# A change to a kernel

A Trainium2 kernel in raw Bass. Each change is traced through the code before it is run; then its result is given, and at the end why.

## The inputs

From the reference program:

~~~python
D_MODEL = 1024
BATCH = 1
SEQ = 256
DEPTH = 4
DEC_BATCH = 8
DEC_SEQ = 1
PAST_LEN = 256
PAGE_SIZE = 128
N_MIXERS = 3
N_LAYERS_A = (DEPTH + 2) // 3
N_LAYERS_B = (DEPTH + 1) // 3
N_LAYERS_C = DEPTH // 3
EPS = 1e-6
A_CHUNK = 128
A_HALF = 3 * D_MODEL
A_GROUPS = 8
A_GROUP_DIM = A_HALF // A_GROUPS
GLA_HEADS = 4
GLA_DK = D_MODEL // 2 // GLA_HEADS
GLA_DV = D_MODEL // GLA_HEADS
GLA_GATE_RANK = 16
GLA_GATE_NORM = 16.0
GLA_CHUNK = 64
GLA_PROJ = 2 * GLA_HEADS * GLA_DK + 2 * GLA_HEADS * GLA_DV + GLA_GATE_RANK
MOBA_HEADS = 16
MOBA_DH = D_MODEL // MOBA_HEADS
MOBA_BLOCK = 256
MOBA_TOPK = 3
MOBA_QBLK = 8
REL_BUCKETS = 32
REL_MAX_DIST = 128
D_FF = -(-8 * D_MODEL // (3 * 256)) * 256
kernel_name = "interleaved_sgu_gla_moba_decoder_step"
~~~

The reference program's inputs, by name, type and shape:

~~~text
x_prompt: float32 [1, 256, 1024]
x_sample: float32 [8, 1, 1024]
cache_k: float32 [1, 20, 128, 16, 64]
cache_v: float32 [1, 20, 128, 16, 64]
page_table: int32 [8, 2]
state_gla: float32 [1, 8, 4, 128, 256]
norm_mix: float32 [4, 1024]
norm_ffn: float32 [4, 1024]
norm_final: float32 [1024]
w_in_a: float32 [2, 1024, 6144]
ln_a_g: float32 [2, 3072]
ln_a_b: float32 [2, 3072]
w_s_a: float32 [2, 8, 128, 128]
b_s_a: float32 [2, 8, 128]
w_out_a: float32 [2, 3072, 1024]
w_in_b: float32 [1, 1024, 3088]
w_gate_b: float32 [1, 16, 512]
b_gate_b: float32 [1, 512]
gn_b: float32 [1, 256]
w_out_b: float32 [1, 1024, 1024]
w_in_c: float32 [1, 1024, 3072]
w_out_c: float32 [1, 1024, 1024]
rel_bias: float32 [32, 16]
w_up: float32 [4, 1024, 5632]
w_down: float32 [4, 2816, 1024]
~~~

## The kernel

This version passes the check below. Parts that the changes do not touch are left out, as marked.

~~~python
from contextlib import ExitStack
import concourse.bass as bass
from concourse import mybir
import numpy as np
F32 = mybir.dt.float32
F32R = mybir.dt.float32r
I32 = mybir.dt.int32
ALU = mybir.AluOpType
ACT = mybir.ActivationFunctionType
AX = mybir.AxisListType
P = 128
D = 1024
DC = D // P
SEQ = 256
NSAMP = 8
TOK = SEQ + NSAMP
# ... lines 17 to 19 left out
HALF = 3 * D
# ... lines 21 to 23 left out
GH, DK, DV = 4, 128, 256
# ... lines 25 to 28 left out
MH, DH = 16, 64
NPAGES = 2
NPOOL = NSAMP * NPAGES * 5 // 4
BUCKETS = 32
MAXDIST = 128
STRIP = 3 * P - 1
NEG = -1e30
FAR = 3e38
DFF = 2816
FC = DFF // P
KC = 8
PW = 256
# ... lines 41 to 47 stand in the diff
def need(eng, sem, value):
    if not isinstance(value, int) or value > 0:
        eng.wait_ge(sem, value)
def run_loop(eng, start, end, body, peel=False):
# ... lines 52 to 67 left out
        self.sem, self.names, self.at = sem, names, 0
        self.number = {n: k + 1 for k, n in enumerate(names)}
        assert len(self.number) == len(names)
    def did(self, instruction, name):
        assert self.names[self.at] == name, (self.names[self.at], name)
        self.at += 1
        instruction.then_inc(self.sem, 1)
    def wait(self, eng, name):
        eng.wait_ge(self.sem, self.number[name])
def make_plan():
    now = dict(piece=0, tile=0, norm=0, func=0, turn=0, act=0)
    phases = {}
    def add(name, **count):
# ... lines 81 to 98 left out
def build(nc, A):
    ph = make_plan()
    with ExitStack() as ctx:
        def sem(name):
            return ctx.enter_context(nc.semaphore(name))
        allps = ctx.enter_context(nc.psum_tensor("banks", [P, 8, 512], F32))
        ps = [allps[:, b, :] for b in range(8)]
# ... lines 106 to 108 left out
        def sb(name, shape, dt=F32):
            size = int(np.prod(shape[1:])) * 4
            start_of[name] = top[0]
            top[0] += -(-size // 32) * 32
            return nc.alloc_sbuf_tensor_at(name, shape, dt, offset=start_of[name])
        def over(name, host, offset, shape, dt=F32):
            start_of[name] = start_of[host] + offset
            return nc.alloc_sbuf_tensor_at(name, shape, dt, offset=start_of[host] + offset)
# ... lines 117 to 120 left out
        xh = sb("xh", [P, DC, TOK], F32R)
        xl = sb("xl", [P, DC, TOK], F32R)
        tbuf = sb("tbuf", [P, BANKS, TOK])
        gbuf = sb("gbuf", [P, BANKS, TOK])
# ... lines 125 to 130 left out
        ones = sb("ones", [P, SEQ])
        ident = sb("ident", [P, P])
        halves = sb("halves", [P, 2])
        own = sb("own", [P, NSAMP])
        head_of = sb("head_of", [P, MH])
# ... lines 136 to 141 stand in the diff
        moments = sb("moments", [P, NBLK, 2])
        lnstd = sb("lnstd", [P, NBLK])
        lninv = sb("lninv", [P, NBLK])
        lnshift = sb("lnshift", [P, NBLK])
        small = sb("small", [P, 16])
# ... lines 147 to 152 stand in the diff
        vt = sb("vt", [P, NBLK, HALF])
        vts = sb("vts", [NSAMP, HALF])
        assert top[0] <= 229344, top[0]
        TAIL = DC * TOK * 4
# ... lines 157 to 187 left out
        ea = over("ea", "vt", 35968, [P, GH, NSAMP])
# ... lines 189 to 193 left out
        v_scratch = nc.dram_tensor("sample_values", [NSAMP, D], F32)
# ... lines 195 to 212 left out
        o_raw = over("o_raw", "actl", 5696, [P, DC, NSAMP])
        strip = over("strip", "acth", TAIL, [P, MH, 2 * P])
# ... lines 215 to 221 stand in the diff
        rows = over("rows", "gs", 2048, [MH, STRIP + 1])
        of_past = over("of_past", "sqsum", 0, [BUCKETS, SEQ + 1])
        sc = over("sc", "sq", 0, [P, NPAGES, P])
# ... lines 225 to 234 stand in the diff
        scratch = nc.dram_tensor("bias_by_distance", [MH, STRIP + 1], F32)
        raw_landed = [sem(f"raw_landed{s}") for s in range(SLOTS)]
        w_hi = sem("w_hi")
        w_lo = sem("w_lo")
        mm_done = sem("mm_done")
        tile_made = sem("tile_made")
        bank_read = sem("bank_read")
# ... lines 242 to 250 left out
        turned = sem("turned")
        unturned = sem("unturned")
# ... lines 253 to 287 left out
        stored = sem("stored")
        state_landed = [sem(f"state_landed{s}") for s in range(4)]
        state_stored = [sem(f"state_stored{s}") for s in range(4)]
        mask_landed = sem("mask_landed")
# ... lines 292 to 300 stand in the diff
        rinv_t_done = sem("rinv_t_done")
        v_read = sem("v_read")
        scratch_landed = sem("scratch_landed")
        strip_landed = sem("strip_landed")
# ... lines 305 to 313 left out
        def store(eng, out, src):
            eng.dma_start(out, src).then_inc(stored, 16)
            STORES.append(1)
# ... lines 317 to 334 left out
        def stream(sp, name):
            pieces, step, n = pieces_of(name)
            base, per = ph[name]["piece"], len(pieces)
            def body(i, shift, between=None):
                for t, (w, c, k, col) in enumerate(pieces):
                    need(sp, w_lo, 2 * per * i + 2 * (base + t - SLOTS + 1))
                    at = i * step + (col + shift)
                    columns = slice(at, at + PW) if isinstance(at, int) else bass.ds(at, PW)
                    sp.dma_start(raw[:, t % SLOTS, 0:k, :], w[:, c:c + k, columns])\
                        .then_inc(raw_landed[t % SLOTS], 16)
                    if between is not None:
                        between(sp, per * i + t)
            if name[0] == "out" and name[1] % 3:
                if name[1] == 1:
                    body(0, 0, lambda sp, n: sp_raw_states(sp, 3 * DC // 2 + n))
# ... lines 350 to 358 stand in the diff
            elif name == ("up", 1):
                for i in range(n):
# ... lines 361 to 378 left out
        def split_lo(dve, number, slot, half, k):
            dve.wait_ge(w_hi, number)
            side = slice(half * P, half * P + P)
            dve.tensor_tensor(wlo[:, slot, 0:k, side], raw[:, slot, 0:k, side],
                              whi[:, slot, 0:k, side].bitcast(F32), ALU.subtract)\
                .then_inc(w_lo, 1)
        def split_next(eng, name, i, t, half, last=False):
# ... lines 386 to 436 left out
            p0, t0 = at["piece"], at["tile"]
# ... lines 438 to 442 left out
            def body(i, first):
                for t in range(2):
                    for half in range(2):
                        pe.wait_ge(w_lo, 4 * i + (2 * (p0 + t) + half + 1))
                        j = 2 * t + half
                        need(pe, bank_read, t0 + 4 * i + j - BANKS + 1)
                        if first and new_norm is not None and j == 0:
                            for c in range(DC):
                                pe.wait_ge(xl_done, DC * new_norm + c + 1)
                                mm = tile_mms(pe, ps[j], t, half, [c], xh, xl, 0, DC)
                        else:
                            mm = tile_mms(pe, ps[j], t, half, range(KC), xh, xl, 0, DC)
                        mm.then_inc(mm_done, 1)
                        if first and new_norm is not None and j == 0:
                            sum_squares(pe, new_norm)
                        if turns_from is not None and not (first and j == 0):
                            turn(i, j - 1)
# ... lines 460 to 468 left out
            def body(i, first):
                for t, (_, c0, k, _) in enumerate(pieces):
                    panel = t // (per // 2)
                    for half in range(2):
                        pe.wait_ge(w_lo, 2 * per * i + (2 * (at["piece"] + t) + half + 1))
                        j = 2 * panel + half
                        if c0 == 0:
                            need(pe, bank_read, at["tile"] + 4 * i + j - BANKS + 1)
                        if first and panel == 0 and half == 0:
                            for c in range(k):
                                pe.wait_ge(al_done, acts["act"] + c0 + c + 1)
                                mm = tile_mms(pe, ps[j], t % SLOTS, half, [c], acth, actl, c0, depth)
                        else:
                            mm = tile_mms(pe, ps[j], t % SLOTS, half, range(k), acth, actl, c0, depth)
                        mm.then_inc(mm_done, 1)
                        if name == ("out", 1):
                            pe_state(pe, 4 * i + j)
# ... lines 486 to 518 left out
            def body(i, last):
                for t in range(per):
                    for half in range(2):
                        whole = t % (per // 2) == per // 2 - 1
                        j = 2 * (t // (per // 2)) + half
                        if whole:
                            new_chunk_vector(dve, 4 * i + j, j, (mm_done, mm_value(name, i, j)), True)
                            if norm is None:
                                scaled_chunk(dve, 4 * i + j)
                        if half == 0:
                            split_next(dve, name, i, t, half, last)
                        if whole and norm is not None:
                            new_chunk_lo(dve, norm, gain_of(name), 4 * i + j)
                        if half == 1:
                            split_next(dve, name, i, t, half, last)
# ... lines 534 to 538 left out
            def body(i, last):
                for t in range(per):
                    for half in range(2):
                        if half == 0:
                            split_next(act, name, i, t, half, last)
                        if t % (per // 2) == per // 2 - 1:
                            m = 4 * i + 2 * (t // (per // 2)) + half
                            if has_norm(name):
                                new_chunk_scalar(act, gain_of(name), m, at["tile"] + m)
                            else:
                                act.wait_ge(bank_read, at["tile"] + m + 1)
                                act.activation(x_sq[:, m, :], x[:, m, :], ACT.Square).then_inc(x_sq_done, 1)
                            if has_norm(name) and at["norm"] in SQUARED:
                                act.activation(x_sq[:, m, :], x[:, m, :], ACT.Square).then_inc(x_sq_done, 1)
                        if half == 1:
                            split_next(act, name, i, t, half, last)
                        if name == ("out", 1):
                            scalar_state(act, m)
# ... lines 557 to 567 left out
            def body(m, first):
                pool.wait_ge(bank_read, m + (for_tiles + 1))
                pool.tensor_tensor(sq[:, :], chunk(x, m), chunk(x, m), ALU.mult)\
                    .then_inc(sq_done, 1)
                pool.wait_ge(sq_done, 2 * m + (base + 2))
                pool.tensor_tensor(sqsum[:, :], sqsum[:, :], sq[:, :], ALU.add).then_inc(sq_done, 1)
                pool.wait_ge(sq_done, 2 * m + (base + 3))
# ... lines 575 to 742 left out
        VS_GROUPS = 5
# ... lines 744 to 753 left out
            pool.wait_ge(tile_made, 1) if layer == 0 else pool.wait_ge(mm_done, 2 * at["piece"])
# ... lines 755 to 977 left out
        def scalar_sgu(act, layer):
            s = sgu_number(layer)
            at, acts = ph[("in", layer)], ph[("mix", layer)]
            def finish_turn(m):
                act.wait_ge(turned, at["turn"] + m + 1)
                act.activation(prompt_cols(vt, m),
                               TURN[m % 2][:, 0:SEQ].rearrange("p (b t) -> p b t", b=NBLK), ACT.Copy)\
                    .then_inc(unturned, 2)
            def high(c):
# ... lines 987 to 989 left out
                    act.wait_ge(shift_done, HC * (s + 1))
# ... lines 991 to 997 stand in the diff
                p, half, j = at["piece"] + i // 2, i % 2, i % BANKS
# ... lines 999 to 1003 left out
                if i == HC + 4:
                    sgu_v.wait(act, ("var", s))
                    sgu_s.did(act.activation(vs_std[:, :], vs_var[:, :], ACT.Sqrt, scale=1.0 / HALF,
                                             bias=eps[:, :]), ("std", s))
                split_hi(act, 16 * (p // 2 + 2), 2 * p + half + 1, i // 2 % SLOTS, half, KC)
                act.wait_ge(bank_read, at["tile"] + i + 1)
                if i < HC:
                    need(act, turned, at["turn"] + i - BANKS + 1)
                    act.activation(vs[:, :, i], tbuf[:, j, SEQ:TOK], ACT.Gelu).then_inc(vs_done, 1)
# ... lines 1013 to 1030 left out
                if HC + 2 <= i < HC + 2 + 2 * LN_STEPS:
# ... lines 1032 to 1036 left out
                    act.activation(v, v, ACT.Identity, scale=lninv[:, b:b + 1],
                                   bias=lnshift[:, b:b + 1]).then_inc(ln_scaled, 1)
# ... lines 1039 to 1158 left out
            p0, t0, w = IN1["piece"], IN1["tile"], gla_v.wait
# ... lines 1160 to 1460 left out
            p0, t0 = IN1["piece"], IN1["tile"]
# ... lines 1462 to 1605 left out
        def sp_samples(sp, piece):
# ... lines 1607 to 1619 left out
            if piece == 2 * NSAMP + 8:
                for slot in range(4):
                    sp.wait_ge(state_stored[slot], 32)
# ... lines 1623 to 1658 stand in the diff
            turn, group = (n - NPG) // 4, (n - NPG) % 4
            return NPAGES * (2 * group + turn // NPAGES) + turn % NPAGES
        def load_page(eng, n):
            page = page_of(n)
            cache = A["cache_k"] if n < NPG else A["cache_v"]
# ... lines 1664 to 1670 stand in the diff
        def pool_moba(pool):
            pool.wait_ge(mm_done, 2 * IN2["piece"])
            pool.wait_ge(ss_done, IN2["norm"])
            for b in range(NSAMP):
                pool.dma_start(relb[:, b, :], A["rel_bias"]).then_inc(bias_landed, 16)
            pool.dma_start(of_strip[:, 0:STRIP], A["c_of_strip"]).then_inc(bias_landed, 16)
            pool.dma_start(of_past[:, :], A["c_of_past"]).then_inc(bias_landed, 16)
            moba_v.wait(pool, "rowneg")
            pool.dma_start(scratch.ap()[:, 0:STRIP], rows[:, 0:STRIP]).then_inc(scratch_landed, 16)
            pool.wait_ge(scratch_landed, 16)
# ... lines 1681 to 1692 stand in the diff
                sp.wait_ge(al_done, ph[("mix", 1)]["act"] + DC)
                for n in range(4):
                    load_page(sp, n)
            if piece == 2:
                sp.wait_ge(mm_done, 2 * IN2["piece"])
                for n in range(4, PAGE_SLOTS):
                    load_page(sp, n)
            if piece >= 8:
                for n in (2 * piece - 8, 2 * piece - 7):
                    sp.wait_ge(keys_multiplied, n - PAGE_SLOTS + 1)
                    load_page(sp, n)
        def sp_pages(sp, first, last):
# ... lines 1705 to 1720 stand in the diff
                q, out = q0 + m - DC, TURN2[m % 2]
                if m < 2 * DC:
                    pe.wait_ge(bank_read, t0 + m + 1)
# ... lines 1724 to 1739 stand in the diff
                        mm = tile_mms(pe, ps[j], slot, half, [c], xh, xl, 0, DC)
                else:
                    mm = tile_mms(pe, ps[j], slot, half, range(KC), xh, xl, 0, DC)
                mm.then_inc(mm_done, 1)
                if i == 0:
                    sum_squares(pe, new_norm)
                if i == 2:
                    pe.wait_ge(rinv_done, IN2["norm"])
# ... lines 1748 to 1752 left out
                if i == 4:
                    pe_rows(pe)
# ... lines 1755 to 1761 stand in the diff
                if i in SPREAD_AT:
                    b = SPREAD_AT[i]
# ... lines 1764 to 1766 left out
                    for e in range(2):
                        mm = pe.matmul(QB[:, e, :], sel[:, b, :], vts[:, e * 512:(e + 1) * 512], start=True,
                                       stop=True, skip_group_check=True)
# ... lines 1770 to 1776 stand in the diff
            for i in range(3 * DC):
                p, half, slot, j = p0 + i // 2, i % 2, i // 2 % SLOTS, i % BANKS
                if i < 2 * DC:
                    dve.wait_ge(mm_done, 2 * p0 + i + 1)
                    if i < DC:
                        dve.scalar_tensor_tensor(out=feat[:, i, :], in0=ps[j][:, 0:TOK], scalar=DH ** -0.5,
                                                 in1=rinv[:, :], op0=ALU.mult, op1=ALU.mult)\
                            .then_inc(bank_read, 1)
# ... lines 1785 to 1795 stand in the diff
            dve.wait_ge(q_ready, b + 1)
            dve.tensor_tensor(prod[:, n % 2, :], page_slot(n), q_row[:, b % 2, :], ALU.mult)\
                .then_inc(keys_multiplied, 1)
            dve.wait_ge(keys_multiplied, n + 1)
            dve.tensor_reduce(sc[:, n % NPAGES, b * MH:(b + 1) * MH], prod[:, n % 2, :]
                              .rearrange("p (h d) -> p h d", h=MH), AX.X, ALU.add)\
                .then_inc(keys_summed, 1)
        def scalar_heads(act):
            p0, q0, t0 = IN2["piece"], IN2["turn"], IN2["tile"]
            def finish_turn(m):
                act.wait_ge(turned, q0 + m - DC + 1)
                bank, side = TURN2[m % 2], slice(m * P, (m + 1) * P)
                if m < 2 * DC:
                    act.activation(vt[:, :, side], bank[:, 0:SEQ].rearrange("p (b t) -> p b t", b=NBLK),
                                   ACT.Copy).then_inc(unturned, 1)
                    act.activation(vts[:, side], bank[0:NSAMP, SEQ:SEQ + P], ACT.Copy).then_inc(unturned, 1)
                    return
                for b in range(NBLK):
                    mm = act.activation(vt[:, b, side], bank[:, b * P:(b + 1) * P], ACT.Copy,
                                        scale=rinv_t[:, b:b + 1])
                mm.then_inc(unturned, 1)
                act.activation(vts[:, side], bank[0:NSAMP, SEQ:SEQ + P], ACT.Copy,
                               scale=rinv_t[0:NSAMP, NBLK:NBLK + 1]).then_inc(unturned, 1)
            scalar_rms(act, IN2["norm"] - 1)
            for i in range(3 * DC):
                p, half, slot = p0 + i // 2, i % 2, i // 2 % SLOTS
# ... lines 1822 to 1828 left out
                if i == 4:
                    act.activation(sel[:, :, :], ident[0:NSAMP, 0:NSAMP].unsqueeze(2)
                                   .broadcast_to([NSAMP, NSAMP, P]), ACT.Copy).then_inc(sel_made, 1)
                if i == DC:
                    for e in range(2):
                        act.wait_ge(q_turned, 4 * e + 4)
# ... lines 1835 to 1844 stand in the diff
                    act.wait_ge(q_spread, b + 1)
                    need(act, keys_multiplied, NPAGES * (b - 1))
                    act.activation(q_row[:, b % 2, :], QB.rearrange("p e d -> p (e d)"), ACT.Copy)\
# ... lines 1848 to 1876 stand in the diff
                        pe.matmul(ACC[:, e, :], new_p[:, :],
                                  vts[:, 2 * D + e * 512:2 * D + (e + 1) * 512], start=True,
                                  stop=False, skip_group_check=True)
                for e in range(2):
                    for g in range(4):
# ... lines 1882 to 1908 stand in the diff
                    did(mm, "sct")
                if k == MP:
# ... lines 1911 to 1915 left out
                if 1 <= k <= MP:
# ... lines 1917 to 1920 left out
                    for e in range(2):
                        for t in range(3):
# ... lines 1923 to 1928 stand in the diff
                    if g:
                        wv(pe, f"lo{g - 1}")
                    for e in range(2):
# ... lines 1932 to 1936 left out
                        pe.matmul(OB[r, P:SEQ], v[0], pr[:, 0:P], start=True, stop=False,
                                  skip_group_check=True)
# ... lines 1939 to 1941 left out
                if k == 2:
                    wv(pe, "spn")
                    for pg in range(NPAGES):
                        mm = pe.transpose(MISC[:, pg * P:(pg + 1) * P],
                                          slog[:, pg * P:(pg + 1) * P], ident[:, :])
# ... lines 1947 to 1969 stand in the diff
                    did(dve.reciprocal(softs[:, i, 2, :, :], softs[:, i, 1, :, :]), f"ri{g}")
                    moba_v.wait(dve, f"ri{g}")
                    for n, (lo, hi) in enumerate(BLOCKS):
# ... lines 1973 to 1994 stand in the diff
                if k == 2:
                    ws(dve, "sex")
                    did(dve.reciprocal(small[:, 2:3], small[:, 1:2]), "sri")
                    moba_v.wait(dve, "sri")
                    did(dve.tensor_scalar(slog[:, :], slog[:, :], small[:, 2:3], None, ALU.mult),
                        "spn")
                    moba_v.wait(dve, "spn")
# ... lines 2002 to 2005 left out
                    did(dve.tensor_copy(new_p[:, :], MISC[0:NSAMP, 384:512]), "np")
                if 3 <= k < MP + 2:
                    c = k - 3
# ... lines 2009 to 2014 stand in the diff
                                          ACC[:, :, :].rearrange("p e (h d) -> p (e h) d", d=DH),
                                          head_of[:, :].unsqueeze(2).broadcast_to([P, MH, DH]), ALU.mult),
                        "ext")
            dve.wait_ge(ah_done, M0["act"] + DC)
            dve.tensor_tensor(actl[:, 0:DC, SEQ:TOK], MISC[:, 0:DC * NSAMP]
                              .rearrange("p (c b) -> p c b", c=DC),
                              acth[:, 0:DC, SEQ:TOK].bitcast(F32), ALU.subtract).then_inc(al_done, DC - 1)
            ws(dve, f"hi{DC - 1}")
            dve.tensor_tensor(actl[:, DC - 1, 0:SEQ], OB, acth[:, DC - 1, 0:SEQ].bitcast(F32),
# ... lines 2024 to 2030 stand in the diff
                                   .rearrange("p (c b) -> p c b", c=DC), ACT.Copy).then_inc(ah_done, DC)
                if k >= 3:
# ... lines 2033 to 2047 stand in the diff
                    if g >= 2:
                        wt(act, f"o{g - 2}")
                    did(act.activation(prob_t[:, g % 2, :, :], TB[:, :, 0:3 * P], ACT.Copy), f"pt{g}")
                if k == 1:
                    wv(act, "smx")
                    did(act.activation(slog[:, :], slog[:, :], ACT.Exp, bias=small[:, 0:1],
                                       accum_out=small[:, 1:2]), "sex")
# ... lines 2055 to 2063 left out
        def _(sp):
# ... lines 2065 to 2070 left out
        def _(pool):
# ... lines 2072 to 2172 left out
    arrays, A = {}, {}
# ... lines 2174 to 2176 left out
        A[name] = nc.dram_tensor(f"in_{name}", a.shape, mybir.dt.from_np(a.dtype),
                                 kind="ExternalInput").ap()
    for name, shape in _OUTS:
        A[name] = nc.dram_tensor(f"out_{name}", shape, F32, kind="ExternalOutput").ap()
# ... lines 2181 to 2183 left out
~~~

## The check

Each version is built for the chip and then run in the instruction-level simulator with its race detector on. The run must end, and the outputs must be finite and agree with the reference within bounds. A version can fail by a data race, a semaphore race, a deadlock, NaN or inf, wrong values, a read of memory that it has not written, or a refusal by the build. The simulator fills memory that was never written with NaN and refuses most reads of bytes that still belong to an earlier tile.

## Change 1, to the kernel above

~~~diff
--- before.py
+++ after.py
@@ -41,7 +41,7 @@
 SLOTS = 2
 BANKS = 4
 COLS = 78
-STORED = 5
+STORED = 4
 PAGE_SLOTS = 8
 NORM_STEPS = 4
 SQ_STEPS = 2 * DC + 1
@@ -136,6 +136,7 @@
         cols = sb("cols", [P, COLS])
         w_rank = sb("w_rank", [P, DC, RANK])
         w_gate = sb("w_gate", [RANK, GH * DK])
+        sb("sel_rest", [P, 3 * P])
         table = sb("table", [1, NSAMP * NPAGES], I32)
         lncols = sb("lncols", [P, 4 * HC])
         stats = sb("stats", [P, NBLK, 6, 6])
@@ -147,6 +148,7 @@
         eps = sb("eps", [P, 1])
         softs = sb("softs", [P, 2, 3, NBLK, 2])
         rinv_t = sb("rinv_t", [P, NBLK + 1])
+        sbias = sb("sbias", [P, SEQ + 1])
         acth = sb("acth", [P, HC, TOK], F32R)
         actl = sb("actl", [P, HC, TOK], F32R)
         feat = sb("feat", [P, HC, TOK])
@@ -215,7 +217,7 @@
         tail_pages = over("tail_pages", "actl", TAIL, [P, 4, D])
         feat_pages = over("feat_pages", "feat", 2 * TAIL, [P, 2, D])
         q_row = over("q_row", "acth", 0, [P, 2, D])
-        sel = over("sel", "tbuf", 0, [NSAMP, NSAMP, P])
+        sel = over("sel", "w_rank", 0, [NSAMP, NSAMP, P])
         prod = over("prod", "actl", 0, [P, 2, D])
         relb = over("relb", "gs", 0, [BUCKETS, NSAMP, MH])
         of_strip = over("of_strip", "gs", 512, [BUCKETS, STRIP + 1])
@@ -225,10 +227,10 @@
         logit = over("logit", "tbuf", 0, [P, 2, 2, 3 * P])
         prob_t = over("prob_t", "xl", 0, [P, 2, 2, 3 * P])
         slog = over("slog", "xl", 6144, [P, SEQ + 1])
-        sbias = over("sbias", "xl", 7200, [P, SEQ + 1])
         ext = over("ext", "xh", 0, [P, D])
-        new_qk = over("new_qk", "xh", 4096, [P, DC, NSAMP])
-        new_z = over("new_z", "xh", 4352, [P, NSAMP, DC, 2])
+        new_qk = over("new_qk", "actl", TAIL + 4 * 4 * D, [P, DC, NSAMP])
+        new_z = over("new_z", "acth", TAIL + 4 * MH * 2 * P, [P, NSAMP, DC, 2])
+        xh_page = over("xh_page", "xh", 0, [P, D])
         new_own = over("new_own", "xh", 4864, [P, NSAMP])
         new_p = over("new_p", "xh", 4896, [NSAMP, P])
         sp_tok = over("sp_tok", "xh", 5408, [P, NPAGES, NSAMP, 2 * MH])
@@ -292,9 +294,10 @@
         q_turned = sem("q_turned")
         q_copied = sem("q_copied")
         keys_landed = [sem(f"keys_landed{s}") for s in range(PAGE_SLOTS)]
-        values_landed = [sem(f"values_landed{s}") for s in range(PAGE_SLOTS)]
+        values_landed = [sem(f"values_landed{s}") for s in range(PAGE_SLOTS + 4)]
         bias_landed = sem("bias_landed")
         sel_made = sem("sel_made")
+        k_stored = sem("k_stored")
         q_spread = sem("q_spread")
         q_ready = sem("q_ready")
         rinv_turned = sem("rinv_turned")
@@ -350,9 +353,8 @@
                     body(1, 0)
                 else:
                     body(0, 0, lambda sp, n: sp_keys(sp, 3 * DC // 2 + n))
-                    sp_pages(sp, NPG + 4, NPG + PAGE_SLOTS)
-                    body(1, 0)
-                    sp_pages(sp, NPG + PAGE_SLOTS, 2 * NPG)
+                    sp_pages(sp, NPG + 4, NPG + PAGE_SLOTS + 4)
+                    body(1, 0, lambda sp, n: sp_pages(sp, NPG + 4 * n, NPG + 4 * n + 4) if n == 3 else None)
             elif name == ("in", 1):
                 for i in range(n):
                     body(i, 0, sp_raw_states)
@@ -991,7 +993,7 @@
                 act.activation(acth[:, c, :], feat[:, c, :], ACT.Copy).then_inc(ah_done, 1)
             scalar_rms(act, at["norm"] - 1)
             if layer:
-                act.wait_ge(stored, 16 * 5)
+                act.wait_ge(stored, 16 * 4)
             highs = gates = 0
             unmixed = 0
             for i in range(2 * HC):
@@ -1623,36 +1625,44 @@
         M0, IN2 = ph[("mix", 2)], ph[("in", 2)]
         NPG = NSAMP * NPAGES
         MP = MH // 2
+        START = 1
         moba_v = Steps(sem("moba_vector"),
-                       ["rows", "rowneg"]
-                       + [n for k in range(MP + 2) for n in (
-                           ([f"l{n}{k}_{e}" for n in "ab" for e in range(2)] if k < MP else [])
+                       ["rows", "rowneg", "bs", "nk", "z0", "z1", "za"]
+                       + [f"l{n}{k}_{e}" for k in range(START + 1) for n in "ab" for e in range(2)]
+                       + [n for k in range(START, MP + 2) for n in (
+                           ([f"l{n}{k}_{e}" for n in "ab" for e in range(2)] if START < k < MP else [])
                            + ([f"ri{k - 1}", f"na{k - 1}", f"nb{k - 1}"] if 1 <= k <= MP else [])
-                           + {0: ["nk", "spz", "z0", "z1", "bs"], 1: ["sl", "sln", "smx"],
-                              2: ["sri", "spn", "own"], 3: ["np"]}.get(k, [])
+                           + {1: ["spz", "sl", "sln", "smx"], 2: ["sri", "spn", "own"], 3: ["np"]}.get(k, [])
                            + ([f"lo{k - 3}"] if k >= 3 else [])
                            + (["ext"] if k == MP - 1 else []))])
         moba_s = Steps(sem("moba_scalar"),
-                       [n for k in range(MP + 3) for n in (
+                       [f"{n}{k}_{e}" for k in range(START + 1) for n in ("ea", "eb") for e in range(2)]
+                       + [n for k in range(START, MP + 3) for n in (
                            ([f"hi{k - 3}"] if k >= 3 else [])
-                           + ([f"{n}{k}_{e}" for n in ("ea", "eb") for e in range(2)] if k < MP else [])
+                           + ([f"{n}{k}_{e}" for n in ("ea", "eb") for e in range(2)] if START < k < MP else [])
                            + ([f"pt{k - 1}"] if 1 <= k <= MP else [])
                            + {1: ["sex"], 2: ["spt0", "spt1"]}.get(k, []))])
         moba_t = Steps(sem("moba_tensor"),
-                       ["rows", "s0"] + [n for k in range(MP + 2) for n in (
+                       ["rows", "bs", "zn"] + [f"s{k}" for k in range(START + 1)]
+                       + [n for k in range(START, MP + 2) for n in (
                            ([f"s{k + 1}"] if k + 1 < MP else [])
-                           + {0: ["bs", "zn"], 1: ["sct"], MP: ["os"]}.get(k, [])
+                           + {1: ["sct"], MP: ["os"]}.get(k, [])
                            + ([f"t{k - 1}"] if 1 <= k <= MP else [])
+                           + ([f"pv{k - 3}"] if 3 <= k < 7 else [])
                            + ([f"o{k - 2}"] if k >= 2 else [])
-                           + (["spt", "pnt"] if k == 2 else [])
-                           + ([f"pv{k - 3}"] if 3 <= k < 7 else []))])
+                           + (["spt", "pnt"] if k == 2 else []))])
         keys_multiplied = sem("keys_multiplied")
         keys_summed = sem("keys_summed")
         SB, ACC, MISC, TB, OB = allps[:, 0:2, :], allps[:, 2:4, :], ps[4], allps[:, 5:7, :], ps[7][:, 0:SEQ]
         BLOCKS = ((0, SEQ), (SEQ, SEQ + P))
         def page_slot(n):
-            n = n % PAGE_SLOTS
+            if NPG + PAGE_SLOTS <= n < NPG + PAGE_SLOTS + 4:
+                return (xh_page[:, :], prod[:, 1, :], vt[:, 0, D:2 * D], vt[:, 1, D:2 * D])[n % 4]
+            n = n % (4 if n >= NPG + PAGE_SLOTS else PAGE_SLOTS)
             return vt[:, n, 0:D] if n < 2 else feat_pages[:, n - 2, :] if n < 4 else tail_pages[:, n - 4, :]
+        def value_place(n):
+            n -= NPG
+            return n if n < PAGE_SLOTS + 4 else n % 4
         def page_of(n):
             if n < NPG:
                 return n
@@ -1664,7 +1674,7 @@
             number = eng.value_load(table[0:1, page:page + 1], min_val=0, max_val=NPOOL - 1)
             eng.dma_start(page_slot(n), cache[0][bass.ds(number, 1), :, :, :]
                           .rearrange("a p h d -> p (a h d)"))\
-                .then_inc((keys_landed if n < NPG else values_landed)[n % PAGE_SLOTS], 16)
+                .then_inc(keys_landed[n % PAGE_SLOTS] if n < NPG else values_landed[value_place(n)], 16)
         def by_key(h, n):
             last = strip[:, h, n - 1:n]
             return bass.AP(tensor=last.tensor, offset=last.offset, ap=[last.ap[0], [-1, n]])
@@ -1681,12 +1691,14 @@
             shifted = bass.AP(tensor=scratch.ap().tensor, offset=0,
                               ap=[[1, P], [STRIP + 1, MH], [1, 2 * P]])
             pool.dma_start(strip[:, :, :], shifted).then_inc(strip_landed, 16)
+            pool.wait_ge(unturned, 2 * (IN2["turn"] + DC))
+            pool.dma_start(A["k_new_prompt"][0, 0].rearrange("(b p) h d -> p b (h d)", p=P),
+                           vt[:, :, D:2 * D]).then_inc(k_stored, 16)
+            store(pool, A["k_new_sample"][0].rearrange("b o h d -> (b o) (h d)"), vts[:, D:2 * D])
             pool.wait_ge(unturned, 2 * (IN2["turn"] + 2 * DC))
-            for name, at in (("k_new", D), ("v_new", 2 * D)):
-                store(pool, A[name + "_prompt"][0, 0].rearrange("(b p) h d -> p b (h d)", p=P),
-                      vt[:, :, at:at + D])
-                store(pool, A[name + "_sample"][0].rearrange("b o h d -> (b o) (h d)"),
-                      vts[:, at:at + D])
+            store(pool, A["v_new_prompt"][0, 0].rearrange("(b p) h d -> p b (h d)", p=P),
+                  vt[:, :, 2 * D:3 * D])
+            store(pool, A["v_new_sample"][0].rearrange("b o h d -> (b o) (h d)"), vts[:, 2 * D:3 * D])
         def sp_keys(sp, piece):
             if piece == 0:
                 sp.wait_ge(table_landed, 16)
@@ -1705,16 +1717,26 @@
             for n in range(first, last):
                 if n < NPG + PAGE_SLOTS:
                     sp.wait_ge(keys_multiplied, n - PAGE_SLOTS + 1)
+                elif n == NPG + PAGE_SLOTS:
+                    sp.wait_ge(mm_done, 2 * IN2["piece"] + 3 * DC)
+                elif n == NPG + PAGE_SLOTS + 1:
+                    sp.wait_ge(keys_summed, NPG)
+                elif n < NPG + PAGE_SLOTS + 4:
+                    sp.wait_ge(k_stored, 16)
                 else:
-                    moba_t.wait(sp, f"pv{(n - NPG - PAGE_SLOTS) // 4}")
+                    moba_t.wait(sp, "pv0")
                 load_page(sp, n)
         QB = allps[:, 6:8, :]
         TURN2 = [ps[4], ps[5]]
         KEYS_FROM = DC + 1
-        SPREAD_AT = {DC + 1: 0, **{DC + 2 * b: b for b in range(1, NSAMP)}}
+        SPREAD_AT = {DC + 1: 0, **{DC + 2 * b - b // 7: b for b in range(1, NSAMP)}}
+        FIRST_PAIRS = {2 * DC + 3: 0, 3 * DC - 3: 1}
+        LATE_SPLITS = {4: (20, 21), 5: (22, 23)}
         def keys_at(i):
-            last = 3 * DC - 1
-            return range(i - KEYS_FROM, NPG if i == last else i - KEYS_FROM + 1) if i >= KEYS_FROM else ()
+            n = i - KEYS_FROM
+            return () if n < 0 else (13, 14) if n == 13 else (n + n // 14,)
+        def value_bank(i):
+            return 2 + i % 2
         def pe_heads(pe, new_norm):
             t0, p0, q0 = IN2["tile"], IN2["piece"], IN2["turn"]
             def turn(m):
@@ -1724,16 +1746,20 @@
                 else:
                     pe.wait_ge(v_read, m - 2 * DC + 1)
                 need(pe, unturned, 2 * (q - 1))
-                src = feat[:, m, :] if m < 2 * DC else gbuf[:, m % BANKS, :]
+                src = feat[:, m, :] if m < 2 * DC else gbuf[:, value_bank(m), :]
                 for b in range(NBLK):
                     pe.transpose(out[:, b * P:(b + 1) * P], src[:, b * P:(b + 1) * P], ident[:, :])
                 pe.transpose(out[0:NSAMP, SEQ:SEQ + P], src[:, SEQ:TOK], ident[:, :]).then_inc(turned, 1)
             for i in range(3 * DC):
-                p, half, slot, j = p0 + i // 2, i % 2, i // 2 % SLOTS, i % BANKS
+                p, half, slot = p0 + i // 2, i % 2, i // 2 % SLOTS
+                j = i % BANKS if i < 2 * DC else value_bank(i)
                 pe.wait_ge(w_lo, 2 * p + half + 1)
-                pe.wait_ge(bank_read, t0 + min(i - BANKS, 2 * DC - 1) + 1)
-                if i >= 2 * DC + BANKS:
-                    pe.wait_ge(v_read, i - BANKS - 2 * DC + 1)
+                if i < 2 * DC:
+                    pe.wait_ge(bank_read, t0 + i - BANKS + 1)
+                elif i < 2 * DC + 2:
+                    pe.wait_ge(bank_read, t0 + i - 1)
+                else:
+                    pe.wait_ge(v_read, i - 2 - 2 * DC + 1)
                 if i == 0:
                     for c in range(DC):
                         pe.wait_ge(xl_done, DC * new_norm + c + 1)
@@ -1755,7 +1781,7 @@
                 if i == DC:
                     pe.wait_ge(bank_read, t0 + DC)
                     pe.wait_ge(rinv_t_done, 1)
-                    moba_v.wait(pe, "rows")
+                    moba_v.wait(pe, "bs")
                     for c in range(DC):
                         pe.transpose(QB[0:NSAMP, c // 4, c % 4 * P:(c % 4 + 1) * P], feat[:, c, SEQ:TOK],
                                      ident[:, :]).then_inc(q_turned, 1)
@@ -1770,7 +1796,28 @@
                     mm.then_inc(q_spread, 1)
                 if i > DC:
                     turn(i - 1)
+                if i == 2 * DC + 2:
+                    moba_v.wait(pe, "z1")
+                    pe.wait_ge(bank_read, t0 + 2 * DC)
+                    moba_t.did(pe.matmul(ps[0][:, 0:1], new_z[:, :, :, :].rearrange("p b c e -> p (b c e)"),
+                                         ones[:, 0:1], start=True, stop=True, skip_group_check=True), "zn")
+                if i in FIRST_PAIRS:
+                    if FIRST_PAIRS[i]:
+                        moba_v.wait(pe, "lb0_1")
+                    else:
+                        moba_v.wait(pe, "za")
+                    score(pe, FIRST_PAIRS[i])
             turn(3 * DC - 1)
+        def score(pe, k):
+            for e in range(2):
+                r = slice(DH * e, DH * e + DH)
+                pe.matmul(SB[:, e, 0:SEQ], feat[r, k, P:SEQ], feat[r, DC + k, 0:SEQ],
+                          start=True, stop=True, skip_group_check=True)
+                mm = pe.matmul(SB[:, e, SEQ:SEQ + P], feat[r, k, 0:P], feat[r, DC + k, 0:P],
+                               start=True, stop=True, skip_group_check=True)
+            moba_t.did(mm, f"s{k}")
+        def late_split(dve, i):
+            split_lo(dve, 2 * (IN2["piece"] + i // 2 + SLOTS) + i % 2 + 1, i // 2 % SLOTS, i % 2, KC)
         def vector_heads(dve):
             t0, p0 = IN2["tile"], IN2["piece"]
             vector_rinv(dve, IN2["norm"] - 1)
@@ -1785,11 +1832,39 @@
                     else:
                         dve.tensor_tensor(feat[:, i, :], ps[j][:, 0:TOK], rinv[:, :], ALU.mult)\
                             .then_inc(bank_read, 1)
-                split_lo(dve, 2 * (p + SLOTS) + half + 1, slot, half, KC)
+                if i < 2 * DC + BANKS:
+                    split_lo(dve, 2 * (p + SLOTS) + half + 1, slot, half, KC)
                 if i == 5:
                     vector_rows(dve)
+                if i == 2 * DC + 1:
+                    sample_products(dve)
+                if i == 2 * DC + 3:
+                    moba_t.wait(dve, "zn")
+                    own_bias = sbias[:, SEQ:SEQ + 1]
+                    moba_v.did(dve.tensor_tensor(own_bias, ps[0][:, 0:1], own_bias, ALU.add), "za")
                 for n in keys_at(i):
                     key_scores(dve, n)
+                if i - 1 in FIRST_PAIRS:
+                    if i - 1 == min(FIRST_PAIRS):
+                        dve.wait_ge(strip_landed, 16)
+                    logits(dve, FIRST_PAIRS[i - 1])
+        def sample_products(dve):
+            did = moba_v.did
+            did(dve.tensor_tensor(new_qk[:, :, :], feat[:, 0:DC, SEQ:TOK], feat[:, DC:2 * DC, SEQ:TOK],
+                                  ALU.mult), "nk")
+            moba_v.wait(dve, "nk")
+            for e in range(2):
+                did(dve.tensor_scalar(new_z[:, :, :, e], new_qk[:, :, :].rearrange("p c b -> p b c"),
+                                      halves[:, e:e + 1], None, ALU.mult), f"z{e}")
+        def logits(dve, k):
+            i = k % 2
+            moba_t.wait(dve, f"s{k}")
+            for n, (lo, hi) in enumerate(BLOCKS):
+                for e in range(2):
+                    moba_v.did(dve.tensor_tensor_reduce(
+                        out=logit[:, i, e, lo:hi], in0=SB[:, e, lo:hi], in1=by_key(2 * k + e, hi - lo),
+                        op0=ALU.add, op1=ALU.min, scale=-1.0, scalar=FAR,
+                        accum_out=softs[:, i, 0, n, e:e + 1]), f"l{'ab'[n]}{k}_{e}")
         def key_scores(dve, n):
             b = n // NPAGES
             dve.wait_ge(keys_landed[n % PAGE_SLOTS], 16 * (n // PAGE_SLOTS + 1))
@@ -1835,10 +1910,10 @@
                         act.activation(vts[:, e * 4 * P:(e + 1) * 4 * P], QB[0:NSAMP, e, :], ACT.Copy)\
                             .then_inc(q_copied, 1)
                 if i >= 2 * DC:
-                    if i >= 2 * DC + BANKS:
-                        act.wait_ge(turned, q0 + i - BANKS - DC + 1)
+                    if i >= 2 * DC + 2:
+                        act.wait_ge(turned, q0 + i - 2 - DC + 1)
                     act.wait_ge(mm_done, 2 * p0 + i + 1)
-                    act.activation(gbuf[:, i % BANKS, :], ps[i % BANKS][:, 0:TOK], ACT.Copy)\
+                    act.activation(gbuf[:, value_bank(i), :], ps[value_bank(i)][:, 0:TOK], ACT.Copy)\
                         .then_inc(v_read, 1)
                 if i in SPREAD_AT:
                     b = SPREAD_AT[i]
@@ -1848,29 +1923,35 @@
                         .then_inc(q_ready, 1)
                 if i > DC:
                     finish_turn(i - 1)
+                if i - 2 in FIRST_PAIRS:
+                    exps(act, FIRST_PAIRS[i - 2])
             finish_turn(3 * DC - 1)
+        def exps(act, k):
+            i = k % 2
+            for n, (lo, hi) in enumerate(BLOCKS):
+                for e in range(2):
+                    moba_v.wait(act, f"l{'ab'[n]}{k}_{e}")
+                    moba_s.did(act.activation(logit[:, i, e, lo:hi], logit[:, i, e, lo:hi], ACT.Exp,
+                                              scale=-1.0, bias=softs[:, i, 0, n, e:e + 1],
+                                              accum_out=softs[:, i, 1, n, e:e + 1]),
+                               f"e{'ab'[n]}{k}_{e}")
         def pe_rows(pe):
             pe.wait_ge(bias_landed, 16 * (NSAMP + 2))
             moba_t.did(pe.matmul(ps[7][0:MH, 0:STRIP], relb[:, 0, :], of_strip[:, 0:STRIP],
                                  start=True, stop=True), "rows")
+            moba_t.did(pe.matmul(ps[6][:, 0:SEQ + 1], relb[:, :, :].rearrange("p b h -> p (b h)"),
+                                 of_past[:, :], start=True, stop=True, skip_group_check=True), "bs")
         def vector_rows(dve):
             moba_t.wait(dve, "rows")
             moba_v.did(dve.tensor_copy(rows[:, P - 1:STRIP], ps[7][0:MH, P - 1:STRIP]), "rows")
             moba_v.did(dve.memset(rows[:, 0:P - 1], NEG), "rowneg")
+            moba_t.wait(dve, "bs")
+            moba_v.did(dve.tensor_copy(sbias[:, :], ps[6][:, 0:SEQ + 1]), "bs")
         def pe_moba(pe):
             did, wv, ws = moba_t.did, moba_v.wait, moba_s.wait
-            pe.wait_ge(bank_read, M0["tile"])
-            pe.wait_ge(v_read, DC)
-            def score(k):
-                for e in range(2):
-                    r = slice(DH * e, DH * e + DH)
-                    pe.matmul(SB[:, e, 0:SEQ], feat[r, k, P:SEQ], feat[r, DC + k, 0:SEQ],
-                              start=True, stop=True, skip_group_check=True)
-                    mm = pe.matmul(SB[:, e, SEQ:SEQ + P], feat[r, k, 0:P], feat[r, DC + k, 0:P],
-                                   start=True, stop=True, skip_group_check=True)
-                did(mm, f"s{k}")
             def sample_values(r):
                 if r == 0:
+                    pe.wait_ge(v_read, DC)
                     wv(pe, "np")
                     ws(pe, "spt1")
                     for e in range(2):
@@ -1882,27 +1963,19 @@
                         n = NPG + 4 * r + g
                         b, pg = page_of(n) // NPAGES, page_of(n) % NPAGES
                         if e == 0:
-                            pe.wait_ge(values_landed[n % PAGE_SLOTS], 16 * (r // 2 + 1))
+                            pe.wait_ge(values_landed[value_place(n)], 16 * (r // 3 + 1))
                         q = slice(32 * g, 32 * g + 32)
                         mm = pe.matmul(ACC[q, e, :], sp_tok[:, pg, b, :],
                                        page_slot(n)[:, e * 512:(e + 1) * 512],
                                        start=False, stop=(r == 3), skip_group_check=True,
                                        tile_position=(0, 32 * g))
                 did(mm, f"pv{r}")
-            score(0)
-            for k in range(MP + 2):
+            for k in range(START, MP + 2):
                 if k + 1 < MP:
                     wv(pe, f"lb{k}_1")
-                    score(k + 1)
-                if k == 0:
+                    score(pe, k + 1)
+                if k == 1:
                     pe.wait_ge(unturned, 2 * (IN2["turn"] + 2 * DC))
-                    did(pe.matmul(MISC[:, 0:SEQ + 1], relb[:, :, :].rearrange("p b h -> p (b h)"),
-                                  of_past[:, :], start=True, stop=True, skip_group_check=True), "bs")
-                    wv(pe, "z1")
-                    did(pe.matmul(MISC[:, 384:385], new_z[:, :, :, :].rearrange("p b c e -> p (b c e)"),
-                                  ones[:, 0:1], start=True, stop=True, skip_group_check=True), "zn")
-                if k == 1:
-                    wv(pe, "bs")
                     pe.wait_ge(keys_summed, NPG)
                     for pg in range(NPAGES):
                         mm = pe.transpose(MISC[:, pg * P:(pg + 1) * P], sc[:, pg, :], ident[:, :])
@@ -1923,6 +1996,8 @@
                             mm = pe.transpose(TB[:, e, t * P:(t + 1) * P],
                                               logit[:, g % 2, e, t * P:(t + 1) * P], ident[:, :])
                     did(mm, f"t{g}")
+                if 3 <= k < 7:
+                    sample_values(k - 3)
                 if 2 <= k < MP + 2:
                     g = k - 2
                     ws(pe, f"pt{g}")
@@ -1947,23 +2022,12 @@
                     did(mm, "spt")
                     wv(pe, "own")
                     did(pe.transpose(MISC[0:NSAMP, 384:512], new_own[:, :], ident[:, :]), "pnt")
-                if 3 <= k < 7:
-                    sample_values(k - 3)
         def vector_moba(dve):
             did, wt, ws = moba_v.did, moba_t.wait, moba_s.wait
-            dve.wait_ge(strip_landed, 16)
-            for k in range(MP + 3):
-                if k < MP:
-                    wt(dve, f"s{k}")
-                    if k >= 2:
-                        wt(dve, f"t{k - 2}")
-                    i = k % 2
-                    for n, (lo, hi) in enumerate(BLOCKS):
-                        for e in range(2):
-                            did(dve.tensor_tensor_reduce(
-                                out=logit[:, i, e, lo:hi], in0=SB[:, e, lo:hi], in1=by_key(2 * k + e, hi - lo),
-                                op0=ALU.add, op1=ALU.min, scale=-1.0, scalar=FAR,
-                                accum_out=softs[:, i, 0, n, e:e + 1]), f"l{'ab'[n]}{k}_{e}")
+            for k in range(START, MP + 3):
+                if START < k < MP:
+                    wt(dve, f"t{k - 2}")
+                    logits(dve, k)
                 if 1 <= k <= MP:
                     g, i = k - 1, (k - 1) % 2
                     ws(dve, f"eb{g}_1")
@@ -1973,22 +2037,12 @@
                         inverse = softs[:, i, 2, n, :].unsqueeze(2).broadcast_to([P, 2, hi - lo])
                         did(dve.tensor_tensor(logit[:, i, :, lo:hi], logit[:, i, :, lo:hi], inverse,
                                               ALU.mult), f"n{'ab'[n]}{g}")
-                if k == 0:
+                if k == 1:
                     dve.wait_ge(mm_done, 2 * ph[("out", 2)]["piece"])
-                    did(dve.tensor_tensor(new_qk[:, :, :], feat[:, 0:DC, SEQ:TOK],
-                                          feat[:, DC:2 * DC, SEQ:TOK], ALU.mult), "nk")
                     did(dve.memset(sp_tok[:, :, :, :], 0.0), "spz")
-                    moba_v.wait(dve, "nk")
-                    for e in range(2):
-                        did(dve.tensor_scalar(new_z[:, :, :, e], new_qk[:, :, :].rearrange("p c b -> p b c"),
-                                              halves[:, e:e + 1], None, ALU.mult), f"z{e}")
-                    wt(dve, "zn")
-                    did(dve.tensor_copy(sbias[:, :], MISC[:, 0:SEQ + 1]), "bs")
-                if k == 1:
                     wt(dve, "sct")
                     did(dve.tensor_tensor(slog[:, 0:SEQ], MISC[:, 0:SEQ], sbias[:, 0:SEQ], ALU.add), "sl")
-                    did(dve.tensor_tensor(slog[:, SEQ:SEQ + 1], MISC[:, 384:385], sbias[:, SEQ:SEQ + 1],
-                                          ALU.add), "sln")
+                    did(dve.tensor_copy(slog[:, SEQ:SEQ + 1], sbias[:, SEQ:SEQ + 1]), "sln")
                     moba_v.wait(dve, "sln")
                     did(dve.tensor_reduce(small[:, 0:1], slog[:, :], AX.X, ALU.max, negate=True),
                         "smx")
@@ -2009,6 +2063,8 @@
                     ws(dve, f"hi{c}")
                     did(dve.tensor_tensor(actl[:, c, 0:SEQ], OB, acth[:, c, 0:SEQ].bitcast(F32),
                                           ALU.subtract), f"lo{c}")
+                for i in LATE_SPLITS.get(k, ()):
+                    late_split(dve, i)
                 if k == MP - 1:
                     wt(dve, "pv3")
                     did(dve.tensor_tensor(ext[:, :].rearrange("p (h d) -> p h d", h=MH),
@@ -2024,7 +2080,7 @@
                               ALU.subtract).then_inc(al_done, 1)
         def scalar_moba(act):
             did, wt, wv = moba_s.did, moba_t.wait, moba_v.wait
-            for k in range(MP + 3):
+            for k in range(START, MP + 3):
                 if k == MP + 1:
                     wt(act, "os")
                     act.activation(acth[:, 0:DC, SEQ:TOK], MISC[:, 0:DC * NSAMP]
@@ -2033,15 +2089,8 @@
                     c = k - 3
                     wt(act, f"o{c}")
                     did(act.activation(acth[:, c, 0:SEQ], OB, ACT.Copy), f"hi{c}")
-                if k < MP:
-                    i = k % 2
-                    for n, (lo, hi) in enumerate(BLOCKS):
-                        for e in range(2):
-                            wv(act, f"l{'ab'[n]}{k}_{e}")
-                            did(act.activation(logit[:, i, e, lo:hi], logit[:, i, e, lo:hi], ACT.Exp,
-                                               scale=-1.0, bias=softs[:, i, 0, n, e:e + 1],
-                                               accum_out=softs[:, i, 1, n, e:e + 1]),
-                                f"e{'ab'[n]}{k}_{e}")
+                if START < k < MP:
+                    exps(act, k)
                 if 1 <= k <= MP:
                     g = k - 1
                     wt(act, f"t{g}")
~~~

### Trace

**Step 1. Inventory of the hunks.**
- `STORED` goes 5→4 and the layer-3 wait goes `16 * 5`→`16 * 4`.
- New SBUF: `sel_rest` 1536 B and `sbias` 1028→1056 B. `sel` moves from `tbuf` to `w_rank`.
- `new_qk` moves to the `actl` end and `new_z` to the `acth` end. `xh_page` aliases `xh`.
- `values_landed` gets 12 semaphores; `k_stored` is new.
- The `("out", 2)` stream loads pages 20..27 after body 0 and 28..31 after piece 3.
- The `Steps` lists start at START=1, with pairs 0 and 1 done in the projection.
- `page_slot`, `value_place`, the `sp_pages` waits and the store order change.
- V tiles use PSUM banks 2 and 3. `bs` goes to ps[6], `zn` to ps[0], scores 0 and 1 to ps[0:2].
- `keys_at`, `SPREAD_AT` and `LATE_SPLITS` change. `sample_values` precedes the `o` matmuls.

**Step 2. Do the Steps asserts hold?**
Vector: i=5 gives rows, rowneg, bs; i=17 gives nk, z0, z1; i=19 gives za; i=20 and i=22 give la/lb of 0 and 1. Then k=1 gives ri0, na0, nb0, spz, sl, sln, smx, and k=2 gives la2.., ri1.., sri, spn, own. At k=3 np precedes lo0, and at k=7 lo4 precedes ext.
Tensor: rows, bs (i=4), zn (i=18), s0 (19), s1 (21); k=1: s2, sct, t0; k=2: s3, t1, o0, spt, pnt; k=3: s4, t2, pv0, o1; k=8: os, t7, o6.
Scalar: exps at i=21 and 23, then pt0, sex; from k=3 hi, exps, pt. All three match their lists.

**Step 3. Do the new overlays fit?**
`sel` is 8*128*4 = 4096 B; `w_rank` 512 + `w_gate` 2048 + `sel_rest` 1536 = 4096. The GLA weights belong to layer 1, and the write comes at i=4 of the next input projection, behind the matmul chain.
`new_z`: 8448+16384 = 24832, plus 512 = 25344, the exact size of `acth`; the strip ends at 24832. `new_qk`: 24832+256 in `actl`, after `tail_pages`. The DFF operand takes 22*1056 = 23232 B, below both.
`sb` totals grow 2592 B. The visible buffers leave room, but lines 117 to 130 are partly left out, so the total cannot be formed.

**Step 4. Does PSUM reuse race in the projection?**
Tile 16 in bank 2 waits `bank_read` t0+15, covering tile 14. Tile 17 in bank 3 waits t0+16, covering tile 15. Tile 18 waits `v_read` 1; tile 23 waits 6, covering tile 21.
Banks 0 and 1 were last used by tiles 12 and 13. `zn` waits t0+16. Score 0 waits `za`, the reader of ps[0]. Score 1 waits `lb0_1`. ACC is guarded by `v_read` DC.
`gbuf` now uses rows 2 and 3, from byte 2112, while `logit` reaches only byte 1920 of `gbuf`. `sel` has left `tbuf`, so logits 0 do not destroy it before spread 7 at i=21.

**Step 5. The ps[6] write by `bs` at i=4.**
PE then waits `"bs"` at i=DC before QB is written, and the copy into `sbias` precedes that. Could the reciprocal transposed near i=2 still sit in ps[6]? PE waits `rinv_t_done` only at i=DC. The lines giving its bank (1748 to 1752, 1822 to 1828) are left out; ps[4] and ps[5] are first overwritten after that wait too, so either bank explains it. The printed lines do not decide this. The sum of squares is settled by the `rinv_done` wait at i=2.

**Step 6. Same-engine dependencies on VectorE.**
The Trainium skill's VectorE page warns that queue order does not make a read after write safe. `nk` reads `feat` chunk 15 at i=17. The preceding `split_lo` waits `w_hi`, whose writer is passed mm number 2*p+half+1 by analogy with the printed `split_hi` call; tile 17 itself waits `bank_read` t0+16. That closes chunk 15.
`z0` and `z1` follow `moba_v.wait(dve, "nk")`. `za` reads `sbias` from `bs`; its wait on `zn` follows PE's wait on z1, step 6, above bs, step 3. `sln` follows `sct`, which follows lb1_1, above za. The ADD has one PSUM input.

**Step 7. Can the projection deadlock?**
At i=19 PE issues the tile and turn(18), then waits `za`. VectorE's split needs only tile 19, then zn from i=18. At i=20 VectorE does key 11 and logits 0, with s0 already issued.
Spread 7 at i=21 needs `keys_multiplied` 12, met by key 11. `keys_at(22)` is (13, 14); key 14 needs `q_ready` 8 from ScalarE at i=21, which waits nothing from VectorE's i=22. `keys_at(23)` is (15,). All sixteen keys appear once. ScalarE's exps at 21 and 23 need logits from 20 and 22.

**Step 8. Late splits and the stream.**
Splits i=20..23 feed output pieces 0 and 1. SP's piece 0 needs `w_lo` 2(base−1), piece 1 needs 2·base, met at i=19. Piece 2 needs the k=4 pair and piece 3 the k=5 pair. Pages 28..31 are issued after piece 3, and PE needs them at k=6. VectorE k=5 waits s5, t3, eb4 and hi2, all independent of pv3. No cycle. The split numbers remain in sequence.

**Step 9. Page places.**
Page 24 writes `xh` after `mm_done` 2*p0+24; `new_own` at 4864 and `sp_tok` at 5408 lie beyond 4096. Page 25 writes `prod[:, 1]` after `keys_summed` 16. Pages 26 and 27 overwrite K in `vt` after `k_stored` 16. Pages 28..31 reuse the places of 16..19 after pv0.
`value_place` gives 0..11, then 0..3; PE waits 16, 16, 16, 32. The second increments begin only after pv0, so no wait is ambiguous.
Does `lo` hit page 25? It occupies `actl` 4096..8191; chunk 3's prompt columns span 3168..4191, an overlap. `lo3` (k=6) waits hi3, which waits o3 at PE k=5, and `sample_values(2)` now precedes o3. The TensorE page says matmuls complete in program order, so the read is finished. `ext` over `xh` waits pv3.

**Step 10. Stores.**
`stored` loses only the K prompt store, so both constants fall by one. K prompt has its own semaphore, which SP waits before reusing the bytes. Its source is complete at `unturned` 2(q0+8). The sample K region in `vts` is not overwritten before layer 3's wait.

**Step 11. Moba entry.**
PE at k=1 waits `unturned` 2(q0+16) before writing ps[4] and later ps[5:7], which also covers the last QB read, earlier on ScalarE. `spz` and `slog` are written after `mm_done` for all of the input projection. `logits(2)` waits t0 and s2.

**Step 12. Weighing.**
No printed line shows a fault. The riskiest access visible is page 25 in `prod[:, 1]` against `lo3`, closed by `sample_values(k - 3)` standing before the `o` matmuls. What remains is the unseen bank of the transposed reciprocal, where a race would arise, and the unseen SBUF total. The forecast is a pass.

Verdict before the run: it passes the check (chance of passing: 76 in 100).

### Result

The version passed the check. It also gave the right result on a Trainium2 chip.

## Why change 1 passed

A near version failed with a semaphore race:

~~~text
SemaphoreRace: PE (I-9888) waits for semaphore $175 values_landed2 >= 16, which can be met by SP (I-833) (incremented it to 16) and also by SP (I-953) (incremented it to 32): on hardware the wait may pass after either.
~~~

From that version to this one:

~~~diff
--- before.py
+++ after.py
@@ -295,5 +295,5 @@
         q_copied = sem("q_copied")
         keys_landed = [sem(f"keys_landed{s}") for s in range(PAGE_SLOTS)]
-        values_landed = [sem(f"values_landed{s}") for s in range(PAGE_SLOTS)]
+        values_landed = [sem(f"values_landed{s}") for s in range(PAGE_SLOTS + 4)]
         bias_landed = sem("bias_landed")
         sel_made = sem("sel_made")
@@ -1661,4 +1661,7 @@
             n = n % (4 if n >= NPG + PAGE_SLOTS else PAGE_SLOTS)
             return vt[:, n, 0:D] if n < 2 else feat_pages[:, n - 2, :] if n < 4 else tail_pages[:, n - 4, :]
+        def value_place(n):
+            n -= NPG
+            return n if n < PAGE_SLOTS + 4 else n % 4
         def page_of(n):
             if n < NPG:
@@ -1672,5 +1675,5 @@
             eng.dma_start(page_slot(n), cache[0][bass.ds(number, 1), :, :, :]
                           .rearrange("a p h d -> p (a h d)"))\
-                .then_inc((keys_landed if n < NPG else values_landed)[n % PAGE_SLOTS], 16)
+                .then_inc(keys_landed[n % PAGE_SLOTS] if n < NPG else values_landed[value_place(n)], 16)
         def by_key(h, n):
             last = strip[:, h, n - 1:n]
@@ -1961,5 +1964,5 @@
                         b, pg = page_of(n) // NPAGES, page_of(n) % NPAGES
                         if e == 0:
-                            pe.wait_ge(values_landed[n % PAGE_SLOTS], 16 * (r // 2 + 1))
+                            pe.wait_ge(values_landed[value_place(n)], 16 * (r // 3 + 1))
                         q = slice(32 * g, 32 * g + 32)
                         mm = pe.matmul(ACC[q, e, :], sp_tok[:, pg, b, :],
~~~

The place most easily broken is the early loading of pages 24 to 27. Their waits in `sp_pages` concern the destination bytes (`mm_done`, `keys_summed`, `k_stored`). None waits for PE to have consumed pages 16 to 19, so their arrival is not ordered with PE's first waits.

In the near version both groups counted on `values_landed[n % PAGE_SLOTS]`. From that index, `values_landed2` belongs to page 18 and then page 26. The message says PE's wait for 16 can be met by SP I-833 (to 16) or by I-953 (to 32). These are most likely the loads of pages 18 and 26. The deciding rule, that a wait must not be satisfiable by either of two increments not ordered with each other, comes from the message. The Trainium skill's DMA page supports it: it asks for one semaphore per in-flight slot.

Here `value_place` gives pages 16 to 27 the indices 0 to 11. Pages 28 to 31 reuse 0 to 3, but only after `moba_t.wait(sp, "pv0")`, and `pv0` follows PE's waits for 16 on those four. `16 * (r // 3 + 1)` asks for 16, 16, 16, then 32. In the earlier passing kernel, pages from 24 on waited for `pv0` or a later step, which protected the shared index.

The trace in hindsight. The forecast was right. Step 9 decided it: it counted indices 0..11, then 0..3, with waits of 16, 16, 16, 32, and placed the second increments after `pv0`. Its overlap of `lo3` with page 25 also recounts: 3168..4191 against 4096..8191, closed by PE order.

Step 3 (the SBUF total), step 5 (the bank of the transposed reciprocal) and step 6 (`w_hi` by analogy with `split_hi`) rested on left-out lines. The build settles the SBUF space; the race-free simulator run found no conflict in ps[6] or on `feat` chunk 15, and the chip's right result agrees for the run made.

To carry over. When loads are issued earlier into new buffers, check the completion semaphores as well as the bytes: where the consumer waits for the earlier load's count alone, and not for the total of both, a load sharing its semaphore must be issued only after that wait has passed or after the earlier load is known to have completed, or have its own semaphore.
